# A change to a kernel

A Trainium2 kernel in raw Bass. Each change is traced through the code before it is run; then its result is given, and at the end why.

## The inputs

From the reference program:

~~~python
D_MODEL = 1024
BATCH = 1
SEQ = 256
DEPTH = 1
CHUNK = 64
N_MEM = 256
A_HEADS = 8
A_HEAD_DIM = 64
A_WIDTH = A_HEADS * A_HEAD_DIM
DECAY_LORA = 64
AAA_LORA = 64
GATE_LORA = 128
LNX_EPS = 64e-5
B_BLOCKS = 8
B_WIDTH = 512
B_BLOCK_DIM = B_WIDTH // B_BLOCKS
B_CONV = 4
LRU_C = 8.0
X_HEADS = 4
X_HEAD_DIM = D_MODEL // X_HEADS
D_FF = 2816
FFN_CONV = 3
NORM_EPS = 1e-6
RWKV_COLS = 3 * A_WIDTH + DECAY_LORA + AAA_LORA + GATE_LORA
P_IN = RWKV_COLS + 2 * B_WIDTH + 2 * D_MODEL
DEPTH_2 = 2
Q_BLOCK = 128
EPS = 1e-6
NEG_INF = -1e30
ROPE_THETA = 500000.0
RET_THETA = 10000.0
RET_HEADS = 4
RET_DK = 64
RET_DV = 128
MLA_HEADS = 8
MLA_Q_RANK = 256
MLA_KV_RANK = 128
MLA_NOPE = 64
MLA_ROPE = 32
MLA_DV = 64
DIFF_HEADS = 4
DIFF_HD = 64
DIFF_ROT = DIFF_HD // 4
N_BRANCH = 3
BRANCH_WIDTH = 512
CROSS_HEADS = 4
CROSS_HD = D_MODEL // CROSS_HEADS
IN_WIDTH = sum(IN_SPLITS)
_drawn_inputs = setup_inputs
def setup_inputs(seed=0):
    out = dict(first_inputs(seed))
    for name, value in second_inputs(seed + 1).items():
        if name != "x":
            out[name + "_2"] = value
    return out
def setup_inputs(seed=0):
    import zlib
    import numpy as np
    out = dict(_drawn_inputs(seed))
    spreads = {}
    factors = {'k_k': 7.45,
     'lnx_b': 3.18,
     'b_rg_a': 8.0,
     'b_rg_x': 8.0,
     'norm_x_g': 5.622,
     'norm_mem_g': 3.348,
     'ffn_conv_b': 2.949,
     'mla_q_norm_2': 8.0,
     'mla_kv_norm_2': 4.313,
     'diff_lambda_2': 5.016}
    for name, (base, spread) in spreads.items():
        noise = np.random.default_rng([zlib.crc32(name.encode()), seed]).standard_normal(out[name].shape)
        drawn = base * np.exp(spread * noise) if base else spread * noise
        out[name] = __import__('jax').numpy.asarray(drawn.astype(out[name].dtype))
    for name, factor in factors.items():
        out[name] = (out[name] * factor).astype(out[name].dtype)
    return out
~~~

## The kernel

This version passes the check below. Parts that the changes do not touch are left out, as marked.

~~~python
import math
from contextlib import ExitStack
import numpy as np
import concourse.bass as bass
from concourse import mybir
F32 = mybir.dt.float32
F32R = mybir.dt.float32r
I32 = mybir.dt.int32
ALU = mybir.AluOpType
ACT = mybir.ActivationFunctionType
AX = mybir.AxisListType
MUL, ADD, SUB, MAX, MIN = ALU.mult, ALU.add, ALU.subtract, ALU.max, ALU.min
T = 256
# ... lines 14 to 21 left out
        self.sem, self.n, self.at, self.known = sem, 0, {}, False
# ... lines 23 to 28 left out
        self.at[name] = self.n
    def now(self):
        return self.sem, self.n
    def after(self, *name):
        return self.sem, self.at[name] if self.known else 1
# ... lines 34 to 40 left out
        self.order, self.held, self.inside, self.bank, self.former = list(range(len(self.tensors))), set(), {}, {}, {}
# ... lines 42 to 54 left out
    def of(self, *name):
        return self.tensors[self.bank[name]]
    def free(self, count, *name):
        self.ended.setdefault(name, {})[count] = count.now()
# ... lines 59 to 63 left out
    def wait_ge(self, sem, n):
        return self
# ... lines 66 to 90 left out
class Order:
    def __init__(self):
        self.steps, self.fill, self.aside, self.quiet, self.still = [], [], [], set(), False
    def put(self, *step):
        if self.still:
            self.quiet.add(len(self.steps))
        self.steps.append(step)
# ... lines 98 to 107 left out
    def filler(self, n=1):
        while n and self.fill:
            if not self.fill[0]:
                self.fill.pop(0)
                continue
            for step in self.fill[0].pop(0):
                if step[0] == "begin_side":
                    self.aside.append(list(step[1]))
                elif step[0] == "flush":
                    self.flush(step[1])
                elif step[0] in ("keys", "values", "px", "py", "gate1", "gate2"):
                    self.work(*step)
                else:
                    self.put(*step)
            n -= 1
# ... lines 123 to 167 left out
def order():
# ... lines 169 to 208 left out
        for step in later:
# ... lines 210 to 221 left out
        for step in range(2, 8):
# ... lines 223 to 254 left out
        for step in mid:
# ... lines 256 to 259 left out
    for step in mem_pieces(0):
# ... lines 261 to 296 left out
    rglru = [("rglru", p) for p in range(23)]
# ... lines 298 to 300 left out
    o.fill.append([[("gate1", n)] + [("gate1_out", n // 2)] * (n % 2) for n in range(1, 16)])
    o.put("km")
    for p in range(5):
        o.put("inputs", 0, p)
        if p < 4:
            o.filler(1)
    o.aside.insert(0, [("inputs", 1, p) for p in range(5)])
    for hf in range(2):
# ... lines 309 to 312 left out
        o.filler(2)
        o.put("turned", hf)
        o.put("pairs", hf)
        o.filler(1)
        o.put("inverse0", hf)
        for lv in range(1, 6):
            o.side()
            o.put("inverse", hf, lv)
        o.put("gv", hf)
        o.filler(1)
        o.put("solve", hf)
        for c in range(4):
            o.side()
            o.filler(1)
            o.put("chunk", hf, c)
# ... lines 328 to 339 stand in the diff
    prepare(1, value_fillers)
# ... lines 341 to 348 stand in the diff
    for k in range(4):
        o.work("out_row", "mix", k)
    cross("mix", "c", lambda: prepare(2, key_fillers))
# ... lines 352 to 361 left out
def mixer(o, l, head, prepare):
# ... lines 363 to 372 left out
    def turn(name, i):
        return "rope", l, name, i
# ... lines 375 to 377 left out
    o.filler(10 ** 6)
    o.put("qa_split", l)
    tiles("rq", 4, turns=[turn("qa", 3), turn("rq", 0)])
    o.put("q_latent", l)
    tiles("mq", 8, turns=[turn("rq", 2), ("k_latent", l), turn("mq", 0), turn("mq", 2)])
# ... lines 383 to 394 left out
    tiles("rg", 4)
    o.fill.append([[("gate2", l, n)] + [("gate2_out", l, n // 2)] * (n % 2) for n in range(24)])
    o.put("lambda", l, 0)
# ... lines 398 to 404 stand in the diff
            o.put("mla_score", l, step - 4)
        elif step < 16:
# ... lines 407 to 431 stand in the diff
        if at < 4:
            o.put("dif_norm", l, 2 + at)
        if n == 2 and m:
            o.put("merged", l, m - 2)
    o.put("merged", l, 6)
    o.filler(2)
    for k in range(4):
        o.work("out_row", s, k)
def const_columns():
# ... lines 441 to 464 left out
    def rope(blocks, theta, dim):
        perm, inv, sign = np.zeros((128, 128)), np.zeros((128, 1)), np.zeros((128, 1))
        f = (1.0 / (np.float32(theta) ** (np.arange(0, dim, 2, dtype=np.float32) / np.float32(dim)))).astype(np.float32)
        for at, half in blocks:
# ... lines 469 to 504 left out
VEC_AT = {}
for _n, _w in VECS1 + VECS2:
    VEC_AT[_n] = sum(w for _, w in VEC_AT.values()), _w
# ... lines 508 to 526 left out
class Memory:
    def __init__(self, nc, ctx):
        def kept(name, shape, dt=F32):
            return ctx.enter_context(nc.sbuf_tensor(name, shape, dt))
        self.cst = kept("cst", [128, NCST])
        self.vec = kept("vec", [128, NV])
        self.raw = kept("raw", [128, RAW, UT * 128])
        self.whi = kept("whi", [128, SPL, UT * 128], F32R)
        self.wlo = kept("wlo", [128, SPL, UT * 128], F32R)
        self.X = kept("X", [128, 2, 1024])
        self.H = kept("H", [128, 8, T], F32R)
# ... lines 538 to 544 stand in the diff
            off = low + (int(kb * 1024) + 31) // 32 * 32
            size = 4
            for d in shape[1:]:
                size *= d
            assert off + size <= nc.sbuf_top, (name, off + size, nc.sbuf_top)
            return nc.alloc_sbuf_tensor_at(name, shape, dt, offset=off)
        def two(name, kb, step, shape, dt=F32):
# ... lines 552 to 563 left out
        self.rope = [[at(f"cs{n}{x}", 119 + 2 * n + i, [128, T]) for i, x in enumerate("cs")] for n in range(3)]
# ... lines 565 to 581 left out
        self.G1 = [at(f"GA{i}", 78.1 + 2 * i, half) for i in range(8)]
# ... lines 583 to 599 left out
        self.GT = [[at(f"GT{n}{i}", 16 + 8 * n + 2 * i, half) for i in range(4)] for n in range(3)]
        self.DT, self.PR = at("DT", 98.6, [128, 4, 384]), two("PR", 104.6, 1.5, [128, 384])
        self.OR, self.lam = at("OR", 107.6, four), at("lam", 111.7, [128, 8])
# ... lines 603 to 606 left out
        self.MG = at("MG", 82.5, full8)
# ... lines 608 to 626 left out
def pair(bank):
    return bank[:, :].rearrange("p (a n) -> p a n", a=2)
# ... lines 629 to 634 left out
def tensor_program(e, m, c, banks, plan, started):
    pe, act, dve, pool = c.pe, c.act, c.dve, c.pool
    C = m.C
    plan.clear()
    def bank_for(*name, hold=False):
        bank = banks.take(*name, hold=hold)
# ... lines 641 to 671 left out
        bank = bank_for(*stage, n // 2, hold=True) if n % 2 == 0 else banks.of(*stage, n // 2)
# ... lines 673 to 739 left out
        at = {}
# ... lines 741 to 763 left out
        bank = bank_for(*name)
# ... lines 765 to 768 left out
        bank = bank_for(*name)
# ... lines 770 to 773 left out
    def head(stage, part):
# ... lines 775 to 781 left out
        for k in (2 * part, 2 * part + 1):
            if k % 4 == 0:
                e.wait_ge(*dve.after("L", s, 1, k // 4))
# ... lines 785 to 818 left out
        bank = bank_for("kn", j)
# ... lines 820 to 825 left out
        name, rows, at, x = (("w_lora_up", 64, 0, 0), ("a_lora_up", 64, 64, 0), ("g_lora_up", 128, 0, 1))[n // 4]
# ... lines 827 to 835 left out
        bank = bank_for("bonus", hf)
# ... lines 837 to 867 left out
    def inverse(hf, lv):
# ... lines 869 to 887 left out
        bank = bank_for("gv", hf)
# ... lines 889 to 897 left out
        bank = bank_for("xat", hf)
# ... lines 899 to 906 left out
        bank = bank_for("u", hf)
# ... lines 908 to 947 left out
    def rglru(p):
# ... lines 949 to 960 left out
        bank = bank_for("end", hf, p)
# ... lines 962 to 968 left out
    def branch_b(n):
        half(("branch_b",), n, [full("w_branch_b", 0, k, 128 * n) for k in range(4)], parts(m.BH, 4), parts(m.BL, 4),
             [dve.after("z")] * 4)
    def branch_a(n):
# ... lines 973 to 978 left out
    def score(s, h):
        t = m.att(s)
        bank = bank_for("score", s, h)
# ... lines 982 to 989 left out
        bank = bank_for("turn", s, h)
# ... lines 991 to 998 left out
        bank = bank_for("attend", s, h)
# ... lines 1000 to 1018 left out
    def rope(l, name, i):
        kind = {"qa": 1, "rq": 0, "mq": 1, "dq": 2}[name]
        w = 1 if name == "qa" else 2
        X = {"qa": m.QA, "rq": m.RQ, "mq": m.MQ, "dq": m.DQ}[name]
        bank = bank_for("rope", l, name, i)
# ... lines 1024 to 1026 left out
    def q_latent(l):
        bank = bank_for("q_latent", l)
# ... lines 1029 to 1031 left out
    def k_latent(l):
# ... lines 1033 to 1050 left out
    def lam(l, p):
        if p:
            bank = bank_for("lambda", l)
            e.wait_ge(*dve.after("lam", l, 0))
            plain(bank[:, 0:2], C["ones"], m.lam[:, 0:2], ("lambda", l))
    def ret_score(l, h):
        rows = slice(64 * (h % 2), 64 * (h % 2) + 64)
        qq, kk = m.RQ[rows, h // 2, :], m.RQ[rows, 2 + h // 2, :]
        bank = bank_for("ret_score", l, h)
        e.wait_ge(*dve.after("rope", l, "rq", 2))
        plain(bank[:, 0:256], kk[:, 0:128], qq)
        plain(bank[:, 256:384], kk[:, 128:256], qq[:, 128:256], ("ret_score", l, h))
    def ret_sum(l, h):
        PR = m.PR[h % 2]
        bank = bank_for("ret_sum", l, h)
# ... lines 1066 to 1071 left out
        bank = bank_for(*name)
# ... lines 1073 to 1077 left out
    def mla_score(l, n):
        if n == 0:
            e.wait_ge(*act.after("mk_rope", l))
            e.wait_ge(*dve.after("rope", l, "mq", 6))
        scores(("mla_score", l, n), m.MQ[0:96, n, :], m.MK[0:96, n, :], slice(0, 96))
    def dif_score(l, h):
        if h == 0:
            e.wait_ge(*dve.after("rope", l, "dq", 6))
# ... lines 1086 to 1088 left out
    def turned2(l, n):
        bank = bank_for("turned2", l, n)
# ... lines 1091 to 1095 left out
        mm.then_inc(*pe.done(("turned2", l, n)))
    def weighed(l, n):
# ... lines 1098 to 1114 left out
        bank = bank_for("head_sums", l, which, j)
# ... lines 1116 to 1118 left out
    def ret_norm(l, p):
# ... lines 1120 to 1122 left out
    def dif_norm(l, p):
        if p in (0, 3):
            head_sums(l, 2, 2 * (p == 3))
    def branch(l, n, i):
# ... lines 1127 to 1132 left out
    run = {"out_row": out_row, "tail": tail, "jt": turned_row, "head": head, "keys": keys, "mem_rms": mem_rms, "values": values, "mem_cols": mem_cols, "w1": w1,
# ... lines 1134 to 1142 left out
        if step in run:
# ... lines 1144 to 1149 left out
def vector_program(e, m, c, banks, started):
    pe, act, dve, pool = c.pe, c.act, c.dve, c.pool
    C, X, H, L = m.C, m.X, m.H, m.L
    split = [0]
    def remainders(upto):
        while split[0] < min(upto, NU):
# ... lines 1156 to 1158 left out
            e.tensor_tensor(m.wlo[:, n % SPL, :], r, h.bitcast(F32), SUB).then_inc(*c.lo.done(n))
            split[0] += 1
    def tt(o, a, b, op, *names):
        e.tensor_tensor(o, a, b, op).then_inc(*dve.done(*names))
    def ts(o, a, s1, s2, op0, op1, *names):
        if s2 is None:
            e.tensor_scalar(o, a, s1, None, op0).then_inc(*dve.done(*names))
        else:
            e.tensor_scalar(o, a, s1, s2, op0, op1).then_inc(*dve.done(*names))
    def stt(o, a, s, b, op0, op1, *names):
        e.scalar_tensor_tensor(out=o, in0=a, scalar=s, in1=b, op0=op0, op1=op1).then_inc(*dve.done(*names))
    def copy(o, a, *names):
        e.tensor_copy(o, a).then_inc(*dve.done(*names))
    def recip(o, a, *names):
        e.reciprocal(o, a).then_inc(*dve.done(*names))
    def own():
        e.wait_ge(*dve.now())
    def first():
        e.wait_ge(c.land["vec"], 16)
    def mem(i, p):
# ... lines 1179 to 1184 left out
        elif p >= 6:
# ... lines 1186 to 1188 left out
            e.tensor_reduce(smm[:, n:n + 128], MEM[:, :, n:n + 128].rearrange("p t n -> p n t"), AX.X, ADD).then_inc(
# ... lines 1190 to 1193 left out
        bank = banks.of("mem_rms", i)
# ... lines 1195 to 1198 left out
        bank = banks.of("keys", i, p)
# ... lines 1200 to 1212 left out
        bank = banks.of("o", p, tb, col)
# ... lines 1214 to 1234 left out
        elif p in POST_ROW:
# ... lines 1236 to 1241 left out
    def jn(s, tb):
# ... lines 1243 to 1251 left out
        bank = banks.of("tx", s, tb, j)
        e.wait_ge(*act.after("h", s, tb, j))
        at = slice(4 * j, 4 * j + 4), slice(128 * tb, 128 * tb + 128)
        tt(L[:, at[0], at[1]], four(bank), H[:, at[0], at[1]].bitcast(F32), SUB, ("L", s, tb, j))
        banks.free(dve, "tx", s, tb, j)
    def mixed(n, o, *names):
# ... lines 1258 to 1260 left out
        stt(o, o, m.vc("mu_shift", n), m.RP[:, n, 1:T + 1], MUL, ADD, *names)
    def lora():
# ... lines 1263 to 1265 left out
        tt(m.WL[:, :, :], m.sqw[:, 0:2, :], m.WH[:, :, :].bitcast(F32), SUB, ("lora",))
    def kk():
        for n in range(4):
# ... lines 1269 to 1271 left out
            ts(KN, K2, m.vc("k_k", n), None, MUL, None, ("kk", n))
    def kn(j, p):
        s2 = m.sqx[:, j:j + 2, :]
        if p == 0:
            e.wait_ge(*act.after("kn", j))
            ts(s2, s2, 1e-12, None, MAX, None)
# ... lines 1278 to 1282 left out
            KN = m.halves[j // 2]["KN"][:, :, :]
            own()
            tt(KN, KN, s2, MUL)
# ... lines 1286 to 1291 stand in the diff
            n = 2 * hf + p
            mixed(n, h["R"][:, p, :])
            mixed(8 + n, h["VF"][:, p, :], ("vf", hf))
        elif p == 2:
# ... lines 1296 to 1298 left out
            e.tensor_tensor_scan(flat(h["LC"][:, :, :]), m.scan[:, :], flat(h["SG"][:, :, :]), 0.0, MUL, ADD).then_inc(*dve.done())
            e.wait_ge(*act.after("lora_up", 3))
            own()
            for q in range(2):
                n = 2 * hf + q
                ts(m.sqw[:, n, :], h["AA"][:, q, :], m.vc("k_a", n), m.km[:, n:n + 1], MUL, ADD)
                own()
                tt(h["K2"][:, q, :], h["K2"][:, q, :], m.sqw[:, n, :], MUL)
        elif p == 3:
            own()
            tt(h["AA"][:, :, :], h["AA"][:, :, :], h["KN"][:, :, :], MUL)
            for q in range(2):
                n = 2 * hf + q
                stt(m.sqw[:, n, :], h["R"][:, q, :], m.vc("r_k", n), h["K2"][:, q, :], MUL, MUL, ("rk", hf))
        else:
            bank = banks.of("bonus", hf)
            e.wait_ge(*pe.after("bonus", hf))
            tt(m.BO[hf][:, :, :], pair(bank), h["VF"][:, :, :], MUL, ("bonus", hf))
# ... lines 1317 to 1350 left out
    def inverse(hf, lv):
# ... lines 1352 to 1363 left out
        bank = banks.of("u", hf)
# ... lines 1365 to 1376 left out
        S = m.St[:, :, :]
# ... lines 1378 to 1394 left out
        elif p in (2, 3):
# ... lines 1396 to 1412 left out
    def rglru(p):
# ... lines 1414 to 1447 left out
        elif 5 <= p < 9:
# ... lines 1449 to 1451 left out
            for j in range(1, 4):
                own()
                stt(XB[:, n, :], PX[:, n, j:j + T], m.vc("conv_b_w", 4 * j + n), XB[:, n, :], MUL, ADD, ("xb", n))
            e.wait_ge(*act.after("xbh", n))
            tt(m.BL[:, n, :], XB[:, n, :], m.BH[:, n, :].bitcast(F32), SUB, ("xbl", n))
# ... lines 1457 to 1459 left out
        elif p == 16:
            own()
            stt(TH[:, :, :], PX[:, :, 0:T], 1.0, TH[:, :, :], ADD, MUL, ("th",))
# ... lines 1463 to 1470 left out
        elif p == 20:
            e.memset(Ag[:, :, 0:1], 0.0).then_inc(*dve.done())
            own()
            e.tensor_tensor_scan(f(Xg), f(Ag), f(TH), 0.0, MUL, ADD).then_inc(*dve.done())
        elif p == 21:
            own()
            e.wait_ge(*act.after("py_gelu"))
            tt(f(Xg), f(Xg), f(PY), MUL, ("hy",))
# ... lines 1479 to 1501 stand in the diff
        banks.free(dve, "q", s, p)
    def greatest(bank, s, scale, causal):
        for qb in range(2):
# ... lines 1505 to 1507 left out
    def score(s, h):
        t = m.att(s)
        s4, E = t["s4"][h % 2], t["E"][h % 2]
        e.wait_ge(*pe.after("score", s, h))
        greatest(banks.of("score", s, h), s4, 1.0 / 16, False)
        ts(s4[:, 2:4], s4[:, 0:2], -1.0 / 16, None, MUL, None, ("max", s, h))
# ... lines 1514 to 1516 left out
        for qb in range(2):
            ts(E[:, qb, :], E[:, qb, :], s4[:, 6 + qb:7 + qb], None, MUL, None, ("weight", s, h))
    def attend(s, h):
        t = m.att(s)
        bank = banks.of("attend", s, h)
        e.wait_ge(*act.after("oh", s, h))
        tt(t["OL"][:, 2 * h:2 * h + 2, :], pair(bank), t["OH"][:, 2 * h:2 * h + 2, :].bitcast(F32), SUB, ("ol", s, h))
        banks.free(dve, "attend", s, h)
    def fin_rest(s, j):
        e.wait_ge(*act.after("hh", s, j))
        tt(m.HL[:, 2 * j:2 * j + 2, :], m.UP[j % 2][:, :, :], m.HH[:, 2 * j:2 * j + 2, :].bitcast(F32), SUB, ("hl", s, j))
# ... lines 1528 to 1607 left out
    def rope(l, name, i):
# ... lines 1609 to 1614 left out
        co, si = m.rope[kind]
        bank = banks.of("rope", l, name, i)
        bv = bank[:, 0:w * T].rearrange("p (a n) -> p a n", a=w)
        e.wait_ge(*pe.after("rope", l, name, i))
        tt(tmp, bv, bc(si[:, :], w), MUL)
        banks.free(dve, "rope", l, name, i)
        tt(XQ, XQ, bc(co[:, :], w), MUL)
        own()
        tt(XQ, XQ, tmp, ADD, ("rope", l, name, i))
    def q_latent(l):
        bank = banks.of("q_latent", l)
        e.wait_ge(*act.after("q_latent", l))
        recip(m.rbq[:, :], bank[:, T:2 * T])
        banks.free(dve, "q_latent", l)
    def k_latent(l):
        e.wait_ge(*act.after("k_latent", l))
        recip(m.rbk[:, :], banks.of("k_latent", l)[:, T:2 * T])
        banks.free(dve, "k_latent", l)
# ... lines 1633 to 1635 left out
        banks.free(dve, "k_cols", l)
    def mk_out(l, p):
        if p == 0:
            own()
# ... lines 1640 to 1649 stand in the diff
        if p == 0:
            a0 = VEC_AT["diff_lambda_2"][0] + 4 * l
            e.memset(lm[:, :], 0.0).then_inc(*dve.done())
            own()
            tt(lm[:, 0:2], m.vec[:, a0:a0 + 4:2], m.vec[:, a0 + 1:a0 + 4:2], MUL, ("lam", l, 0))
        else:
            e.wait_ge(*act.after("lam", l))
            tt(lm[:, 4:5], lm[:, 3:4], lm[:, 2:3], SUB)
            own()
            ts(lm[:, 4:5], lm[:, 4:5], -li, None, ADD, None)
    def ret_score(l, h):
        bank = banks.of("ret_score", l, h)
# ... lines 1662 to 1664 left out
        if h >= 2:
            e.wait_ge(*pe.after("ret_sum", l, h - 2))
        tt(m.PR[h % 2][:, :], bank[:, 0:384], m.DT[:, h, :], MUL, ("pr", l, h))
        banks.free(dve, "ret_score", l, h)
    def out_of_head(l, which, h, *name):
        copy(m.OR[:, h, :], banks.of(*name)[:, 0:256], ("or", l, which, h))
        banks.free(dve, *name)
    def ret_sum(l, h):
        e.wait_ge(*pe.after("ret_sum", l, h))
        out_of_head(l, 0, h, "ret_sum", l, h)
    def softmax(name, s4, scale):
# ... lines 1676 to 1701 left out
    def weighed(l, n):
        if n < 8:
            if n % 2:
                bank = banks.of("weighed", l, n // 2)
                e.wait_ge(*act.after("yh", l, 1, n // 2))
                tt(m.BRL[1][:, n // 2, :], bank[:, 0:256], m.BRH[1][:, n // 2, :].bitcast(F32), SUB, ("yl", l, 1, n // 2))
                banks.free(dve, "weighed", l, n // 2)
        else:
            e.wait_ge(*pe.after("weighed", l, n))
            out_of_head(l, 2, n - 8, "weighed", l, n)
# ... lines 1712 to 1715 left out
    def split_head(l, n, j):
        e.wait_ge(*act.after("yh", l, n, j // 2))
        tt(m.BRL[n][:, j:j + 2, :], m.OR[:, j:j + 2, :], m.BRH[n][:, j:j + 2, :].bitcast(F32), SUB, ("yl", l, n, j // 2))
    def ret_norm(l, p):
        if p in (1, 2, 5, 6):
            norm_recip(l, 0, {1: 0, 2: 1, 5: 2, 6: 3}[p])
        elif p in (4, 8):
            split_head(l, 0, 2 * (p == 8))
    def dif_norm(l, p):
# ... lines 1725 to 1727 left out
        elif p in (2, 5):
            j = 0 if p == 2 else 2
            norm_recip(l, 2, j + 1)
            own()
            stt(m.OR[:, j:j + 2, :], m.OR[:, j:j + 2, :], 1.0 - li, m.SQ[:, j:j + 2, :], MUL, MUL, ("dn", l, j))
# ... lines 1733 to 1749 stand in the diff
           "end": end, "rglru": rglru, "branch_b_out": branch_b_out, "branch_a_out": branch_a_out,
# ... lines 1751 to 1757 stand in the diff
        if step == "weights":
            remainders(started[n] + a[0])
        elif n not in QUIET and (n and started[n] != started[n - 1] or step == "keys"):
            remainders(started[n] + SPL)
        if step in run:
            run[step](*a)
def scalar_program(e, m, c, banks, started):
    pe, act, dve, pool = c.pe, c.act, c.dve, c.pool
    X, H, L = m.X, m.H, m.L
    split, warm = [0], [0]
    def first_halves(upto):
        while split[0] < min(upto, NU):
# ... lines 1770 to 1773 left out
            e.activation(m.whi[:, n % SPL, :], m.raw[:, n % RAW, :], ACT.Copy).then_inc(*c.hi.done(n))
            split[0] += 1
    def do(o, a, f, *names, **kw):
        e.activation(o, a, f, **kw).then_inc(*act.done(*names))
    def own():
        e.wait_ge(*act.now())
    def table(f):
        warm[0] = (warm[0] + 1) % 8
        do(m.scr[:, warm[0]:warm[0] + 1], m.num(4), f)
    def first():
        e.wait_ge(c.land["vec"], 16)
# ... lines 1785 to 1798 left out
    def root(name, divisor, bias=0, mult=1.0):
        bank = banks.of(*name)
# ... lines 1801 to 1833 left out
    def jn(s, tb):
# ... lines 1835 to 1849 left out
    def w1_out(p):
        bank = banks.of("w1", p)
        e.wait_ge(*pool.after("zero"))
# ... lines 1853 to 1868 left out
    def kn(j, p):
        if p == 0:
            e.wait_ge(*pe.after("kn", j))
            do(m.sqx[:, j:j + 2, :], pair(banks.of("kn", j)), ACT.Sqrt, ("kn", j))
            banks.free(act, "kn", j)
    def lora_out(p):
        bank = banks.of("lora_up", p)
        dst = m.GG[p - 4] if p > 3 else m.halves[p % 2][("SG", "AA")[p // 2]]
        e.wait_ge(*pe.after("lora_up", 2 * p + 1))
        for q in range(2):
            src = bank[:, q * T:(q + 1) * T]
            if p > 3:
                do(dst[:, q, :], src, ACT.Copy, ("lora_up", p))
            else:
                do(dst[:, q, :], src, ACT.Sigmoid, ("lora_up", p), bias=m.vc(("w0", "a0")[p // 2], 2 * (p % 2) + q))
        banks.free(act, "lora_up", p)
    def biased(name, p, dst, at):
        bank = banks.of(name, p)
        e.wait_ge(*pe.after(name, 2 * p + 1))
        for q in range(2):
            do(dst[:, q, :], bank[:, q * T:(q + 1) * T], ACT.Identity, (name, p), bias=m.vc("b_in", at + 2 * p + q))
        banks.free(act, name, p)
    def px_out(p):
        biased("px", p, m.PX[:, 2 * p:2 * p + 2, 3:T + 3], 14)
    def py_out(p):
        biased("py", p, m.PY[:, 2 * p:2 * p + 2, :], 18)
# ... lines 1895 to 1901 stand in the diff
        do(m.E2[:, :, :], LC[:, :, :], ACT.Exp, ("e2", hf), scale=-C_W)
        do(m.E3[:, :, :], LC[:, :, :], ACT.Exp, ("e3", hf), scale=C_W)
        do(E1[:, :, :], E1[:, :, :], ACT.Exp, ("e1", hf), scale=-C_W)
    def turned(hf):
        for x in (3, 1, 2, 0):
            e.wait_ge(*pe.after("turned", hf, x))
            do(m.TM[hf][:, x, :, :], pair(banks.of("turned", hf, x)), ACT.Copy, ("tm", hf, x))
            banks.free(act, "turned", hf, x)
    def inverse0(hf):
        for g in range(2):
            e.wait_ge(*pe.after("inverse0", hf, g))
            do(m.XX[g][:, :, :], four(banks.of("inverse0", hf, g)), ACT.Copy, ("xx", hf, g))
            banks.free(act, "inverse0", hf, g)
    def inverse(hf, lv):
        for g in range(2):
            e.wait_ge(*pe.after("ox", hf, lv, g))
            do(m.YY[g][:, :, :], four(banks.of("ox", hf, lv, g)), ACT.Copy, ("yy", hf, lv, g))
            banks.free(act, "ox", hf, lv, g)
    def gv(hf):
        e.wait_ge(*pe.after("gv", hf))
        do(m.GV[:, :, :, :].rearrange("p b h n -> p (b h n)"), banks.of("gv", hf)[:, :], ACT.Copy, ("gv", hf))
        banks.free(act, "gv", hf)
    def solve(hf):
        e.wait_ge(*pe.after("xat", hf))
        do(m.XAT[:, :, :], pair(banks.of("xat", hf)), ACT.Copy, ("xat", hf))
# ... lines 1927 to 1943 left out
    def rglru(p):
# ... lines 1945 to 1952 left out
        elif 5 <= p < 9:
            e.wait_ge(*dve.after("xb", p - 5))
            do(m.BH[:, p - 5, :], m.XB[:, p - 5, :], ACT.Copy, ("xbh", p - 5))
        elif p in (9, 10):
            name, dst, bias = (("w_rg_a", Ag, "b_rg_a"), ("w_rg_x", m.Xg, "b_rg_x"))[p - 9]
            for n in (0, 2):
                bank = banks.of(name, n)
                e.wait_ge(*pe.after(name, n + 1))
                for q in range(2):
                    do(dst[:, n + q, :], bank[:, q * T:(q + 1) * T], ACT.Sigmoid, (name, n + q), bias=m.vc(bias, n + q))
                banks.free(act, name, n)
        elif 11 <= p < 15:
# ... lines 1965 to 1967 left out
            for n in (0, 1) if p % 2 else (2, 3):
                if p < 13:
                    do(TH[:, n, :], Ag[:, n, :], ACT.Tanh, scale=w[7][:, n:n + 1])
                else:
                    do(Ag[:, n, :], Ag[:, n, :], ACT.Exp, ("exp_a",), scale=w[7][:, n:n + 1])
        elif p == 16:
            do(flat(m.PY[:, :, :]), flat(m.PY[:, :, :]), ACT.Gelu_apprx_tanh, ("py_gelu",))
        elif p == 17:
            e.wait_ge(*dve.after("th"))
            do(flat(TH[:, :, :]), flat(TH[:, :, :]), ACT.Sqrt, ("mult",), scale=-1.0)
# ... lines 1978 to 1992 stand in the diff
    def score(s, h):
        t = m.att(s)
        bank, s4 = banks.of("score", s, h), t["s4"][h % 2]
# ... lines 1996 to 1998 left out
        for qb in range(2):
            do(t["E"][h % 2][:, qb, :], bank[:, 256 * qb:256 * qb + 256], ACT.Exp, ("exp", s, h), bias=s4[:, 2 + qb:3 + qb],
               scale=1.0 / 16, accum_out=s4[:, 4 + qb:5 + qb])
        banks.free(act, "score", s, h)
    def turn(s, h):
# ... lines 2004 to 2006 left out
        do(m.att(s)["PT"][h % 2][:, :, :], pair(banks.of("turn", s, h)), ACT.Copy, ("pt", s, h))
        banks.free(act, "turn", s, h)
    def attend(s, h):
        e.wait_ge(*pe.after("attend", s, h))
        do(m.att(s)["OH"][:, 2 * h:2 * h + 2, :], pair(banks.of("attend", s, h)), ACT.Copy, ("oh", s, h))
    def values_out(i, p):
        for tb in range(2):
# ... lines 2014 to 2016 left out
            do(m.VV[:, tb, 512 * p:512 * p + 512], banks.of(*name)[:, :], ACT.Copy, ("values", i), scale=m.mem(i)[5][:, tb:tb + 1])
# ... lines 2018 to 2052 left out
    def k_latent(l):
        root(("k_latent", l), 128)
        root_cols(("k_cols", l), 128)
    def mk_rope(l):
        e.wait_ge(*dve.after("rope", l, "qa", 3))
        do(m.MK[64:96, :, :], bc(m.QA[64:96, 3, :], 8), ACT.Copy, ("mk_rope", l))
    def columns_out(name, dst):
        def f(l):
            if name == "mv":
                e.wait_ge(*dve.after("k_cols", l))
            for tb in range(2):
                scale = m.rcol[:, 2 + tb:3 + tb] if name == "mv" else 1.0
# ... lines 2065 to 2072 left out
    def lam(l, p):
# ... lines 2074 to 2078 left out
        bank = banks.of(*name)
# ... lines 2080 to 2085 left out
    def mla_score(l, n):
        if n >= 2:
            e.wait_ge(*pe.after("turned2", l, n - 2))
        softmax(("mla_score", l, n), m.E[n % 2], m.s4[n % 2], 96 ** -0.5)
    def dif_score(l, h):
        i = h % 2
        e.wait_ge(*pe.after("turned2", l, 6 + h))
# ... lines 2093 to 2096 left out
    def turned2(l, n):
        PT, v = m.PT[n % 2], pair(banks.of("turned2", l, n))
        e.wait_ge(*pe.after("turned2", l, n))
        if n >= 2:
            e.wait_ge(*pe.after("weighed", l, n - 2))
# ... lines 2102 to 2107 left out
    def ret_sum(l, h):
        head_square(l, 0, h)
    def weighed(l, n):
        if n >= 8:
            head_square(l, 2, n - 8)
        elif n % 2:
            e.wait_ge(*pe.after("weighed", l, n))
            do(m.BRH[1][:, n // 2, :], banks.of("weighed", l, n // 2)[:, 0:256], ACT.Copy, ("yh", l, 1, n // 2))
    def head_root(l, which, j):
        e.wait_ge(*pe.after("head_sums", l, which, j))
        do(m.SQ[:, j:j + 2, :], pair(banks.of("head_sums", l, which, j)), ACT.Sqrt, ("head_norm", l, which, j), bias=m.num(0),
           scale=1.0 / 128)
        banks.free(act, "head_sums", l, which, j)
    def split_head(l, n, j, *ready):
        e.wait_ge(*ready)
        do(m.BRH[n][:, j:j + 2, :], m.OR[:, j:j + 2, :], ACT.Copy, ("yh", l, n, j // 2))
    def ret_norm(l, p):
        if p == 0:
            table(ACT.Sqrt)
            head_root(l, 0, 0)
            head_root(l, 0, 2)
            table(ACT.Exp)
        elif p in (4, 8):
            j = 2 * (p == 8)
            split_head(l, 0, j, *pool.after("rg", l, j))
    def dif_norm(l, p):
        if p == 0:
            table(ACT.Sqrt)
# ... lines 2136 to 2166 stand in the diff
        elif n not in QUIET and (n and started[n] != started[n - 1] or step == "keys"):
            first_halves(started[n] + SPL)
        if step in run:
            run[step](*a)
def pool_program(e, m, c):
    pe, act, dve, pool = c.pe, c.act, c.dve, c.pool
    X = m.X
    def tt(o, a, b, op, *names):
        e.tensor_tensor(o, a, b, op).then_inc(*pool.done(*names))
    def zero():
        e.wait_ge(*dve.after("L", "x0", 1, 1))
        e.memset(m.RP[:, :, 0:1], 0.0).then_inc(*pool.done())
        e.memset(m.PX[:, :, 0:3], 0.0).then_inc(*pool.done(("zero",)))
    def jn(s, tb):
        if s == "f" and tb == 0:
            for g in m.GP:
                e.memset(g[:, :, 0:2], 0.0).then_inc(*pool.done(("zero_gp",)))
    def inverse(hf, lv):
        for g in range(2):
            if lv == 1:
                e.wait_ge(*dve.after("mt", hf))
            else:
# ... lines 2189 to 2198 stand in the diff
            o = m.OR[:, j:j + 2, :]
            e.wait_ge(*dve.after("hr", l, 0, j + 1))
            tt(o, o, m.SQ[:, j:j + 2, :], MUL)
            e.wait_ge(*act.after("silu", l, j // 2))
# ... lines 2203 to 2215 stand in the diff
            run[step](*a)
def sync_program(e, m, c, ins, out, started):
    pe, act, dve, pool = c.pe, c.act, c.dve, c.pool
# ... lines 2219 to 2230 left out
    def first():
        e.dma_start(m.vec[:, :], ins["vec"]).then_inc(c.land["vec"], 16)
# ... lines 2233 to 2239 left out
    def mem_load(i):
        if i in (3, 5):
            e.wait_ge(*pe.after("weighed", i // 2 - 1, 11))
# ... lines 2243 to 2247 left out
    def jn(s, tb):
# ... lines 2249 to 2254 left out
    def row(s):
# ... lines 2256 to 2258 left out
        elif former in POST_ROW:
            e.wait_ge(*dve.after("yg", former))
        if s[0] == "m":
            e.wait_ge(*pe.after("turned2", s[1], 11))
        row_of(POST_ROW[s], m.row, c.land["row", s])
    def prow(s):
# ... lines 2265 to 2270 left out
        if s[0] == "c" and s != "c":
            e.wait_ge(*pe.after("ret_sum", s[1], 3))
# ... lines 2273 to 2278 left out
    run = {"first": first, "mem_load": mem_load, "load1": load1, "jn": jn, "load2": load2, "row": row, "prow": prow, "last": last}
# ... lines 2280 to 2282 left out
        if step in run:
            run[step](*a)
class Events:
    def __init__(self, nc, ctx):
# ... lines 2287 to 2290 left out
        self.land = {n: sem("landed_" + n) for n in ("vec", "cst", "x", "msk", "scan", "pos")}
# ... lines 2292 to 2304 left out
        banks = Banks(m.ps)
# ... lines 2306 to 2380 left out
~~~

## The check

Each version is built for the chip and then run in the instruction-level simulator with its race detector on. The run must end, and the outputs must be finite and agree with the reference within bounds. A version can fail by a data race, a semaphore race, a deadlock, NaN or inf, wrong values, a read of memory that it has not written, or a refusal by the build. The simulator fills memory that was never written with NaN and refuses most reads of bytes that still belong to an earlier tile.

## Change 1, to the kernel above

~~~diff
--- before.py
+++ after.py
@@ -328,12 +328,9 @@
     o.side(10 ** 6)
     o.aside.append([("end", 1, p) for p in range(6)])
     o.filler(10 ** 6)
-    o.put("sig1", 0)
-    o.put("sig1", 1)
     for n in range(8):
         o.work("branch_b", n)
         if n % 2:
-            o.put("sig1", n // 2 + 2)
             o.put("branch_b_out", n // 2)
     o.side(10 ** 6)
     o.put("prow", "c")
@@ -341,8 +338,6 @@
     for n in range(8):
         o.work("branch_a", n)
         if n % 2:
-            if n // 2 + 6 < 8:
-                o.put("sig1", n // 2 + 6)
             o.put("branch_a_out", n // 2)
     o.put("branch_a_end")
     o.filler(3)
@@ -398,7 +393,7 @@
     o.filler(1)
     o.put("lambda", l, 1)
     o.put("load2", l)
-    for step in range(18):
+    for step in range(19):
         if step < 4:
             o.put("ret_score", l, step)
         elif step < 12:
@@ -407,25 +402,25 @@
             o.put("dif_score", l, step - 12)
         if 1 <= step < 5:
             o.put("ret_sum", l, step - 1)
-        if 5 <= step < 17:
+        if 5 <= step < 13:
             o.put("turned2", l, step - 5)
-        if step >= 6:
+        elif 14 <= step < 18:
+            o.put("turned2", l, step - 6)
+        if 6 <= step < 14:
             o.put("weighed", l, step - 6)
+        elif step >= 15:
+            o.put("weighed", l, step - 7)
         if 5 <= step < 14:
             o.put("ret_norm", l, step - 5)
-        if step >= 16:
-            o.put("dif_norm", l, step - 16)
-        o.filler(2 if step in (4, 5) else 1)
+        if step >= 17:
+            o.put("dif_norm", l, step - 17)
+        o.filler(2 if step > 11 else 1)
     o.filler(10 ** 6)
     o.put("row", s)
     o.put("prow", ("c", l))
     prepare(3 + 2 * l, value_fillers)
     order2 = [(m, n) for m in range(0, 8, 2) for n in (0, 1)] + [(m, 2) for m in range(0, 8, 2)]
-    o.put("sig2", l, *order2[0])
-    o.put("sig2", l, *order2[1])
     for at, (m, n) in enumerate(order2):
-        if at + 2 < len(order2):
-            o.put("sig2", l, *order2[at + 2])
         for q in range(2):
             o.work("branch", l, n, m + q)
         o.put("branch_out", l, n, m)
@@ -538,7 +533,7 @@
         self.L = kept("L", [128, 8, T], F32R)
         self.rcol = kept("rcol", [128, 4])
         self.st = kept("st", [128, 32])
-        self.scr = kept("scr", [128, 8])
+        self.scr, self.gb = kept("scr", [128, 8]), kept("gb", [128, 16])
         self.ps = [ctx.enter_context(nc.psum_tensor(f"ps{i}", [128, 512], F32)) for i in range(8)]
         low = (nc.sbuf_base + 31) // 32 * 32
         def at(name, kb, shape, dt=F32):
@@ -1286,6 +1281,8 @@
     def km():
         a = VEC_AT["k_a"][0]
         ts(m.km[:, :], m.vec[:, a:a + 4], -1.0, 1.0, MUL, ADD)
+        a = VEC_AT["b_in"][0] + 22
+        ts(m.gb[:, :], m.vec[:, a:a + 16], 0.5, None, MUL, None, ("gb",))
     def inputs(hf, p):
         h = m.halves[hf]
         if p < 2:
@@ -1479,23 +1476,26 @@
         elif p == 22:
             e.wait_ge(*act.after("zh"))
             tt(f(m.BL), f(Xg), f(m.BH).bitcast(F32), SUB, ("z",))
+    def gated(g, bank, *names):
+        stt(g, g, 1.0, pair(bank), ADD, MUL, *names)
     def branch_b_out(p):
-        g = m.G1[4 + p][:, :, :]
-        e.wait_ge(*act.after("sig1", p))
+        e.wait_ge(*act.after("gate1", 4 + p))
         e.wait_ge(*pe.after("branch_b", 2 * p + 1))
-        tt(g, pair(banks.of("branch_b", p)), g, MUL, ("gb", p))
+        gated(m.G1[4 + p][:, :, :], banks.of("branch_b", p))
         banks.free(dve, "branch_b", p)
     def merge1(p):
         e.wait_ge(*act.after("gh", p))
-        tt(L[:, 2 * p:2 * p + 2, :], m.G1[p][:, :, :], H[:, 2 * p:2 * p + 2, :].bitcast(F32), SUB, ("gl", p))
+        stt(L[:, 2 * p:2 * p + 2, :], m.G1[p][:, :, :], 0.5, H[:, 2 * p:2 * p + 2, :].bitcast(F32), MUL, SUB, ("gl", p))
     def branch_a_out(p):
         g = m.G1[p][:, :, :]
         if p:
             merge1(p - 1)
-        e.wait_ge(*act.after("sig1", 4 + p))
+        e.wait_ge(*act.after("gate1", p))
         e.wait_ge(*pe.after("branch_a", 2 * p + 1))
-        tt(g, pair(banks.of("branch_a", p)), g, MUL, ("ga", p))
+        gated(g, banks.of("branch_a", p))
         banks.free(dve, "branch_a", p)
+        own()
+        tt(g, g, m.G1[4 + p][:, :, :], ADD, ("g", p))
     def q_out(s, p):
         e.wait_ge(*pe.after("q", s, 2 * p + 1))
         copy(m.att(s)["Q"][:, 2 * p:2 * p + 2, :], pair(banks.of("q", s, p)), ("q", s, p))
@@ -1640,10 +1640,6 @@
         e.wait_ge(*pe.after("mk", l, 2 * p + 1))
         tt(m.MK[0:64, 2 * p:2 * p + 2, :], pair(banks.of("mk", l, p))[0:64], bc(m.rbk[0:64, :], 2), MUL, ("mk", l))
         banks.free(dve, "mk", l, p)
-    def gate2_out(l, p):
-        e.wait_ge(*pe.after("gate2", l, 2 * p + 1))
-        copy(m.GT[p // 4][p % 4][:, :, :], pair(banks.of("gate2", l, p)), ("gate2", l, p))
-        banks.free(dve, "gate2", l, p)
     def lam(l, p):
         li = 0.8 - 0.6 * math.exp(-0.3 * l)
         lm = m.lam
@@ -1733,17 +1729,22 @@
             split_head(l, 2, j)
     def branch_out(l, n, i):
         g = m.GT[n][i // 2][:, :, :]
-        bank = pair(banks.of("branch", l, n, i // 2))
-        e.wait_ge(*act.after("sig2", l, i, n))
+        bank = banks.of("branch", l, n, i // 2)
+        mg = m.MG[:, i:i + 2, :]
+        e.wait_ge(*act.after("gate2", l, 4 * n + i // 2))
         e.wait_ge(*pe.after("branch", l, n, i + 1))
         if n == 0:
-            tt(m.MG[:, i:i + 2, :], bank, g, MUL, ("mg", l, i))
+            stt(mg, g, 1.0, pair(bank), ADD, MUL, ("mg", l, i))
         else:
-            tt(g, bank, g, MUL, ("gt", l, n, i))
+            gated(g, bank, ("gt", l, n, i))
         banks.free(dve, "branch", l, n, i // 2)
+        if n == 2:
+            own()
+            e.wait_ge(*pool.after("mg", l, i))
+            tt(mg, mg, g, ADD, ("mg", l, 2, i))
     def merged(l, i):
         e.wait_ge(*act.after("mh2", l, i // 2))
-        tt(L[:, i:i + 2, :], m.MG[:, i:i + 2, :], H[:, i:i + 2, :].bitcast(F32), SUB, ("ml2", l, i // 2))
+        stt(L[:, i:i + 2, :], m.MG[:, i:i + 2, :], 0.5, H[:, i:i + 2, :].bitcast(F32), MUL, SUB, ("ml2", l, i // 2))
     run = {"first": first, "mem": mem, "jy": jy, "jx": jx, "jn": jn, "jh": jh, "mem_rms": mem_rms, "keys_out": keys_out, "mem_cols": mem_cols,
            "lora": lora, "kk": kk, "kn": kn, "km": km, "inputs": inputs,
            "scaled": scaled, "pairs": pairs, "inverse0": inverse0, "inverse": inverse, "gv": gv, "solve": solve, "chunk": chunk,
@@ -1751,7 +1752,7 @@
            "branch_a_end": lambda: merge1(3), "q_out": q_out, "score": score, "attend": attend, "fin_out": fin_out, "fin_end": fin_end, "angles": angles,
            "qa_out": copied("qa", m.QA), "qa_split": qa_split, "rq_out": copied("rq", m.RQ), "mq_out": mq_out,
            "dq_out": copied("dq", m.DQ),
-           "rope": rope, "q_latent": q_latent, "k_latent": k_latent, "mk_out": mk_out, "gate2_out": gate2_out, "lambda": lam,
+           "rope": rope, "q_latent": q_latent, "k_latent": k_latent, "mk_out": mk_out, "lambda": lam,
            "ret_score": ret_score, "ret_sum": ret_sum, "mla_score": mla_score, "dif_score": dif_score, "weighed": weighed,
            "ret_norm": ret_norm, "dif_norm": dif_norm, "branch_out": branch_out, "merged": merged}
     for n, (step, *a) in enumerate(STEPS):
@@ -1895,7 +1896,13 @@
     def gate1_out(p):
         if p == 2:
             e.wait_ge(*pe.after("yu", 0, 3))
-        biased("gate1", p, m.G1[p], 22)
+        bank = banks.of("gate1", p)
+        e.wait_ge(*dve.after("gb"))
+        e.wait_ge(*pe.after("gate1", 2 * p + 1))
+        for q in range(2):
+            do(m.G1[p][:, q, :], bank[:, q * T:(q + 1) * T], ACT.Tanh, ("gate1", p), bias=m.gb[:, 2 * p + q:2 * p + q + 1],
+               scale=0.5)
+        banks.free(act, "gate1", p)
     def scaled(hf):
         LC, E1 = m.halves[hf]["LC"], m.E1
         e.wait_ge(*dve.after("e1", hf))
@@ -1978,15 +1985,11 @@
         elif p == 22:
             e.wait_ge(*dve.after("hy"))
             do(flat(m.BH[:, :, :]), flat(m.Xg[:, :, :]), ACT.Copy, ("zh",))
-    def sig1(k):
-        g = m.G1[(k + 4) % 8][:, :, :]
-        own()
-        do(g, g, ACT.Sigmoid, ("sig1", k))
     def merge1(p):
         if p == 0:
             e.wait_ge(*pe.after("gate1", 15))
-        e.wait_ge(*pool.after("g", p))
-        do(H[:, 2 * p:2 * p + 2, :], m.G1[p][:, :, :], ACT.Copy, ("gh", p))
+        e.wait_ge(*dve.after("g", p))
+        do(H[:, 2 * p:2 * p + 2, :], m.G1[p][:, :, :], ACT.Copy, ("gh", p), scale=0.5)
     def branch_a_out(p):
         if p:
             merge1(p - 1)
@@ -2136,31 +2139,30 @@
             head_root(l, 2, 0)
         elif p == 3:
             head_root(l, 2, 2)
-            table(ACT.Sigmoid)
         elif p in (2, 5):
             j = 2 * (p == 5)
             split_head(l, 2, j, *dve.after("dn", l, j))
-    def sig2(l, i, n):
-        g = m.GT[n][i // 2][:, :, :]
-        e.wait_ge(*dve.after("gate2", l, 4 * n + i // 2))
-        do(g, g, ACT.Sigmoid, ("sig2", l, i, n))
+    def gate2_out(l, p):
+        e.wait_ge(*pe.after("gate2", l, 2 * p + 1))
+        do(m.GT[p // 4][p % 4][:, :, :], pair(banks.of("gate2", l, p)), ACT.Tanh, ("gate2", l, p), scale=0.5)
+        banks.free(act, "gate2", l, p)
     def merged(l, i):
         if i == 0:
             e.wait_ge(*pe.after("gate2", l, 23))
-        e.wait_ge(*pool.after("mg", l, 2, i))
-        do(H[:, i:i + 2, :], m.MG[:, i:i + 2, :], ACT.Copy, ("mh2", l, i // 2))
+        e.wait_ge(*dve.after("mg", l, 2, i))
+        do(H[:, i:i + 2, :], m.MG[:, i:i + 2, :], ACT.Copy, ("mh2", l, i // 2), scale=0.5)
     run = {"first": first, "mem": mem, "mem_rms": lambda i: root(("mem_rms", i), 1024),
            "mem_cols": lambda i: root_cols(("mem_cols", i), 1024), "tail": tail, "jy": jy, "jx": jx, "jn": jn, "jh": jh,
            "w1_out": w1_out, "lora": lora, "kk": kk,
            "kn": kn, "lora_out": lora_out, "px_out": px_out, "py_out": py_out, "gate1_out": gate1_out, "scaled": scaled,
            "turned": turned, "inverse0": inverse0, "inverse": inverse, "gv": gv, "solve": solve, "chunk": chunk, "end": end,
-           "rglru": rglru, "sig1": sig1, "branch_a_out": branch_a_out, "branch_a_end": lambda: merge1(3), "score": score,
+           "rglru": rglru, "branch_a_out": branch_a_out, "branch_a_end": lambda: merge1(3), "score": score,
            "turn": turn, "attend": attend, "values_out": values_out,
            "fin_out": fin_out, "angles": angles, "qa_split": qa_split, "q_latent": lambda l: root(("q_latent", l), 256),
            "k_latent": k_latent, "mk_rope": mk_rope, "mv_out": columns_out("mv", m.MV),
            "rv_out": columns_out("rv", m.RV), "dv_out": columns_out("dv", m.DV),
            "rg_out": rg_out, "lambda": lam, "mla_score": mla_score, "dif_score": dif_score, "turned2": turned2,
-           "ret_sum": ret_sum, "weighed": weighed, "ret_norm": ret_norm, "dif_norm": dif_norm, "sig2": sig2, "merged": merged}
+           "ret_sum": ret_sum, "weighed": weighed, "ret_norm": ret_norm, "dif_norm": dif_norm, "gate2_out": gate2_out, "merged": merged}
     for n, (step, *a) in enumerate(STEPS):
         if step == "weights":
             first_halves(started[n] + a[0])
@@ -2189,10 +2191,6 @@
                 e.wait_ge(*pe.after("ox", hf, lv - 1, g))
             tt(m.MO[g][:, :, :], m.MT[hf][g][:, :, 0:128], bc(m.msk[:, 512 + 128 * lv:640 + 128 * lv], 4, 128), MUL,
                ("mo", hf, lv, g))
-    def branch_a_out(p):
-        g = m.G1[p][:, :, :]
-        e.wait_ge(*dve.after("ga", p))
-        tt(g, g, m.G1[4 + p][:, :, :], ADD, ("g", p))
     def ret_norm(l, p):
         if p in (3, 7):
             j = 2 * (p == 7)
@@ -2203,13 +2201,11 @@
             e.wait_ge(*pool.now())
             tt(o, o, m.RG[:, j:j + 2, :], MUL, ("rg", l, j))
     def branch_out(l, n, i):
-        if n:
-            e.wait_ge(*dve.after("gt", l, n, i))
-            if n == 2:
-                e.wait_ge(*pool.after("mg", l, 1, i))
+        if n == 1:
+            e.wait_ge(*dve.after("gt", l, 1, i))
             mg = m.MG[:, i:i + 2, :]
-            tt(mg, mg, m.GT[n][i // 2][:, :, :], ADD, ("mg", l, n, i))
-    run = {"zero": zero, "jn": jn, "inverse": inverse, "branch_a_out": branch_a_out, "ret_norm": ret_norm,
+            tt(mg, mg, m.GT[1][i // 2][:, :, :], ADD, ("mg", l, i))
+    run = {"zero": zero, "jn": jn, "inverse": inverse, "ret_norm": ret_norm,
            "branch_out": branch_out}
     for step, *a in STEPS:
         if step in run:
~~~

### Trace

1. Hunks in order:
   - order(): every `sig1` put is removed.
   - mixer(): the step loop grows from 18 to 19. `turned2`/`weighed` for heads 8..11 and `dif_norm` move one step later, filler counts change, and `sig2` puts go.
   - Memory: new `gb` [128,16] F32.
   - DVE `km` fills `gb`. `branch_b_out`, `merge1`, `branch_a_out`, `branch_out` and `merged` switch to `(g+1)*bank` and 0.5. DVE `gate2_out` goes.
   - ACT: `gate1_out` becomes Tanh, `sig1`/`sig2` go, `gate2_out` arrives, and both merges get `scale=0.5`.
   - Pool: `branch_a_out` goes; `branch_out` keeps only n == 1.

2. Is the arithmetic equal? sigmoid(x+b) = 0.5(1+tanh(0.5x+0.5b)).
   - ACT computes func(scale*in+bias), as the Trainium skill (ScalarE: Activation LUTs) states, so `scale=0.5, bias=m.gb` gives tanh(0.5x + 0.5b).
   - `gb` is 0.5 times b_in columns 22..37. The old code used `biased(..., 22)` with `at + 2 * p + q`; p=0 reads gb column 0 (b_in 22), p=7,q=1 reads column 15 (b_in 37).
   - The sums are halved once: H takes `scale=0.5`, L takes 0.5*G1 - H. The second merge does likewise with MG. gate2 had no bias before and has none now. Values agree.

3. Is `gb` written before its first read? `o.fill.append` of the gate1 pieces is followed directly by `o.put("km")`, and those pieces are drained only by later fillers. DVE marks `("gb",)`, and ACT runs `e.wait_ge(*dve.after("gb"))`. The old `("gb", p)` is another tuple and is gone. The tile adds 64 bytes per partition; the total cannot be formed from the printed lines, and the growth is small.

4. First merge, p = 0.
   - `branch_b_out(0)` waits act gate1 4 and pe branch_b 1, then rewrites G1[4].
   - `branch_a_out(0)` waits act gate1 0 and pe branch_a 1, rewrites G1[0], frees the bank, runs `own()`, adds G1[4] and marks ("g",0). `own()` covers both DVE writes.
   - ACT `merge1(0)` now waits `dve.after("g", 0)`, then writes H; DVE `merge1` waits gh before reading H. At p=3 the tail is `branch_a_end`.
   - ACT reaches gh(p-1) after dve g(p-1), issued before DVE asks for gh(p-1). No cycle. H is still guarded by pe gate1 15.

5. Operands: `stt(g, g, 1.0, pair(bank), ADD, MUL)` has one SBUF and one PSUM tensor input, and the skill's PSUM page allows VectorE one PSUM input. The tiles cover 128 partitions, so starts match. The gate2 Tanh reads PSUM and writes fp32 SBUF, legal on ScalarE.

6. Second merge, order2 = (0,0),(0,1),(2,0)...(6,1),(0,2)...(6,2).
   - At i=0: n=0, DVE writes MG and marks ("mg",l,0). n=1, DVE writes GT[1][0] and marks gt; Pool waits `dve.after("gt", l, 1, 0)`, a later DVE count than the MG write, then adds and marks pool ("mg",l,0).
   - n=2: DVE rewrites GT[2][0], runs `own()`, waits `pool.after("mg", l, 0)`, adds and marks ("mg",l,2,0). ACT `merged` waits exactly that name.
   - The middle trip i=4 and last i=6 use the same indices; `merged` 6 follows the loop. Pool's n == 1 work precedes every n == 2, so no cycle.

7. gate2_out on ACT: p maps to GT[p//4][p%4]. `branch_out` waits act gate2 `4*n + i//2`; for n=2,i=6 that is 11, GT[2][3]. Good. The bank is now freed by `banks.free(act, ...)` after the only reader.
   - Can ACT write GT (16 to 40 KiB) while DVE still touches an earlier tile there? PE `head` waits dve L before the projections, and DVE finishes in order, so everything DVE did before the norm is ordered ahead of gate2. The l=0 branch readers are among those: DVE reads GT[0] and GT[2], and DVE n=2 waits for Pool's GT[1] reads. Mixer tiles whose addresses are left out cannot be tested; nothing printed overlaps.

8. Removed sig2 waits: did they also order the MG write (82.5 KiB) after ACT work? DVE still waits pe branch(l,0,1), issued after PE weighed 11. PE weighed consumes the ACT copy into PT, so ACT up to turned2 11 should be behind it, though that wait itself stands in left-out lines. The remaining ACT work (head squares, roots) is on tiles still live beside MG.

9. The shifted schedule: ACT `dif_score(h)` waits `pe.after("turned2", l, 6 + h)`.
   - Step 12, h=0: turned2 6 was at step 11. Step 13, h=1: turned2 7 at step 12.
   - Step 14, h=2: needs turned2 8, put in the same step after dif_score 2. Step 15, h=3: needs turned2 9, also later in the same step.
   - Does that close a cycle? PE's dif_score 2 and turned2 8 do not need ACT's exp of head 2; turned2 8 consumes the weights of head 0, from step 12. PE therefore reaches it while ACT waits.
   - Could turned2 8 take a bank that only ACT's dif_score 2 frees? Only dif_score 2's own banks are such, taken immediately before. With 8 banks and a few held, a rotation picks older ones, freed earlier on ACT or DVE. The body of `take` is left out; `self.order` and `former` suggest that rotation.

10. Remaining distances.
   - ACT turned2 n waits weighed n-2: turned2 8 (step 14) needs weighed 6 (step 12); turned2 10 (16) needs weighed 8 (15); turned2 11 (17) needs weighed 9 (16). Fine.
   - weighed 8..11 run at 15..18, one step after their turned2. dif_norm 0 at 17 needs weighed 9 at 16; p=1 is at 18; p=2..5 come in the branch loop, and p=3 follows weighed 11. OR rewriting at 15 is later than ret_norm's last step, 13.

11. Fillers: 12 + 14 = 26 in the loop against 20 before, for 24 gate pieces with one filler ahead; `o.filler(10 ** 6)` drains any rest before the branches. Dropping the `table` call removes a scratch write.

12. Every new access closes on printed waits. The riskiest is ACT's write of E for dif heads 2 and 3 after the delayed transposes; `turned2, 6 + h` covers it, and no cycle appears through banks. Residual risk lies in unseen tile addresses under GT and in bank selection. Forecast: a pass.

Verdict before the run: it passes the check (chance of passing: 83 in 100).

### Result

The version failed with a data race.

~~~text
RaceCondition: Single-core race (core 0)
WRITE(GA4_146) without proper synchronization with prior op WRITE(GP0_69) which is Pool instruction #28, but this WRITE is only synchronized with Pool instructions through #27.
Prior Instruction I-24219 :  PL Memset out=[dt.float32@GP0_69_set:[[516, 128], [258, 2], [1, 2]]] mode=Const constant=0  update:S[done_pool]++1
Current Instruction I-21004 : ACT Activation wait:S[done_pe]>=182 out=[dt.float32@GA4_146_set:[[512, 128], [1, 256]]] in=[dt.float32@ps5_set:[[512, 128], [1, 256]], dt.float32@gb_set+8:[[16, 128], [1, 1]], 0.5, 0] func=ActivationFunctionType.Tanh  update:S[done_act]++1
~~~

## Trying a fix

The earlier access is Pool's memset of GP0, Pool instruction #28; the later one is ACT's Tanh into GA4, with bias `gb_set+8`, so `gate1_out(4)`. ACT's chain reaches Pool only through #27. The memset stands in Pool's `jn("f", 0)`, which has no wait. Formerly Pool's `branch_a_out` waited for DVE `("ga", p)`, and queue order held the memset behind that. Deleting that function took away this order too: after the last `inverse` Pool runs straight into the memset, before the gates that share those bytes are written. The repair must order the memset after G1's use. DVE's `("g", 3)` follows all its gate1 waits and its last read of G1[4..7], and comes after the old `("ga", 3)`. Pool's remaining `ret_norm` and `branch_out` keep their DVE waits.

~~~diff
--- before.py
+++ after.py
@@ -2182,4 +2182,5 @@
     def jn(s, tb):
         if s == "f" and tb == 0:
+            e.wait_ge(*dve.after("g", 3))
             for g in m.GP:
                 e.memset(g[:, :, 0:2], 0.0).then_inc(*pool.done(("zero_gp",)))
~~~

The memset now starts after DVE's last sum of gates, hence after every gate1 write and every read of G1[4..7]. DVE needs only Pool's earlier `inverse` work to reach that mark, so no cycle closes. No count changes and no space is taken. The order is at least as strong as the old one through `("ga", 3)`. The remaining risk is a second fault in the mixers, which this run may not have reached: banks, or tiles under GT. Chance of passing: 82 in 100.

The patched version passed the check.

The run confirms that the wait closes the race and that no second fault shows in the simulator; nothing ran on a chip. The patch cures the order and gives up only an early memset. "DVE needs only Pool's earlier `inverse` work" is false: ACT's `w1_out` also waits for `pool.after("zero")`. That the steps put Pool's `jn("f", 0)` after the `branch_a` steps, on which the absence of a cycle rests, stands in left-out lines; the run that passed bears it out. "After G1's use" is too wide: `merge1(3)` reads G1[3] after `("g", 3)`, as it did after `("ga", 3)`.

## Why change 1 failed

The rule, from the message: a write must be synchronized with another engine's earlier write to the same bytes. Before the change the chain ran from ACT's `gate1_out` through `sig1` to DVE's `ga`, then Pool.

A chip can be harmed too. The Trainium skill (Trainium Architecture — The Big Picture) says engines synchronize only through semaphores. Gate values would overwrite the padding zeros, and no printed line restores them.

The trace in hindsight. No step visited Pool's `jn`. Step 1 notes only "Pool: `branch_a_out` goes", without its wait on `ga`. Step 4 tests the moved add for DVE and ACT and finds "No cycle", but not what Pool loses with the wait. Step 8 asks what removed waits had ordered, but only for `sig2`.

The printed Pool program would have shown the risk: `jn` has no `wait_ge` and writes `m.GP`, so only earlier waits on Pool's queue could order it. Neither the address of GP nor the place of `jn("f", 0)` among the steps is printed, so the overlap with G1 and the lost order could not be proved from the code alone; the message reports both.

Step 12's "Every new access closes on printed waits" looks at new accesses, while a kept one had become unordered. Its "riskiest" access, ACT's write of E, was not the fault, and its residual risk under GT and in bank selection was not where the race lay. The filler count in step 11 and the distances in steps 9 and 10 hold.

To carry over. When work moves off an engine's queue together with its wait, check the later instructions left on that queue: an access that its own waits do not order, such as a padding memset into shared space, may have relied on the removed one.
